# A change to a kernel

A Trainium2 kernel in raw Bass. Each change is traced through the code before it is run; then its result is given, and at the end why.

## The inputs

From the reference program:

~~~python
D_MODEL = 1024
BATCH = 1
SEQ = 512
DEPTH = 1
DEC_BATCH = 1
DEC_SEQ = 32
PAST_LEN = 512
CHUNK = 64
N_META = 16
Q_BLOCK = 128
HEAD_DIM = 64
SB_HEADS = 8
DSA_HEADS = 8
DSA_KV_HEADS = 2
DSA_GROUP = DSA_HEADS // DSA_KV_HEADS
IDX_HEADS = 8
IDX_DIM = 64
TOPK_MAX = 256
ROPE_THETA = 10000.0
N_GROUPS = 4
EXPERTS_PER_GROUP = 8
N_EXPERTS = N_GROUPS * EXPERTS_PER_GROUP
EXPERT_TOPK = 2
EXPERT_DIM = 256
EPS = 1e-6
SB_WIDTH = SB_HEADS * HEAD_DIM
DSA_WIDTH = DSA_HEADS * HEAD_DIM
DSA_KV_WIDTH = DSA_KV_HEADS * HEAD_DIM
SB_SCALE = HEAD_DIM ** -0.5
ATTN_SCALE = HEAD_DIM ** -0.5
IDX_SCALE = IDX_DIM ** -0.5
IDX_W_SCALE = IDX_HEADS ** -0.5
IN_SPLIT_SIZES = (SB_WIDTH, SB_WIDTH, SB_WIDTH, DSA_WIDTH, DSA_KV_WIDTH, DSA_KV_WIDTH,
                  IDX_HEADS * IDX_DIM, IDX_DIM, IDX_HEADS, D_MODEL, D_MODEL)
IN_SPLITS = tuple(sum(IN_SPLIT_SIZES[:i + 1]) for i in range(len(IN_SPLIT_SIZES) - 1))
IN_COLS = sum(IN_SPLIT_SIZES)
_drawn_inputs = setup_inputs
def setup_inputs(seed: int = 0) -> dict:
    key = jax.random.key(seed)
    ks = jax.random.split(key, 24)
    f32 = jnp.float32
    nrm = lambda k, shape, scale: scale * jax.random.normal(k, shape, f32)
    return {
        'x_prompt': nrm(ks[0], (BATCH, SEQ, D_MODEL), 1.0),
        'x_sample': nrm(ks[1], (DEC_BATCH, DEC_SEQ, D_MODEL), 1.0),
        'cache_sb_k': nrm(ks[2], (DEPTH, DEC_BATCH, PAST_LEN, SB_HEADS, HEAD_DIM), 1.0),
        'cache_sb_v': nrm(ks[3], (DEPTH, DEC_BATCH, PAST_LEN, SB_HEADS, HEAD_DIM), 1.0),
        'cache_dsa_k': nrm(ks[4], (DEPTH, DEC_BATCH, PAST_LEN, DSA_KV_HEADS, HEAD_DIM), 1.0),
        'cache_dsa_v': nrm(ks[5], (DEPTH, DEC_BATCH, PAST_LEN, DSA_KV_HEADS, HEAD_DIM), 1.0),
        'cache_idx_k': nrm(ks[6], (DEPTH, DEC_BATCH, PAST_LEN, IDX_DIM), 1.0),
        'meta_tokens': nrm(ks[7], (N_META, D_MODEL), 1.0),
        'norm1_g': 1.0 + nrm(ks[8], (DEPTH, D_MODEL), 0.02),
        'w_in': nrm(ks[9], (DEPTH, D_MODEL, IN_COLS), D_MODEL ** -0.5),
        'dsa_q_norm_g': 1.0 + nrm(ks[10], (DEPTH, HEAD_DIM), 0.02),
        'dsa_k_norm_g': 1.0 + nrm(ks[11], (DEPTH, HEAD_DIM), 0.02),
        'w_sb_branch': nrm(ks[12], (DEPTH, SB_WIDTH, D_MODEL), SB_WIDTH ** -0.5),
        'w_dsa_branch': nrm(ks[13], (DEPTH, DSA_WIDTH, D_MODEL), DSA_WIDTH ** -0.5),
        'w_out': nrm(ks[14], (DEPTH, D_MODEL, D_MODEL), D_MODEL ** -0.5),
        'norm2_g': 1.0 + nrm(ks[15], (DEPTH, D_MODEL), 0.02),
        'w_group': nrm(ks[16], (DEPTH, D_MODEL, N_GROUPS), D_MODEL ** -0.5),
        'w_router': nrm(ks[17], (DEPTH, D_MODEL, N_EXPERTS), D_MODEL ** -0.5),
        'w_gate': nrm(ks[18], (DEPTH, N_EXPERTS, D_MODEL, EXPERT_DIM), D_MODEL ** -0.5),
        'w_up': nrm(ks[19], (DEPTH, N_EXPERTS, D_MODEL, EXPERT_DIM), D_MODEL ** -0.5),
        'w_down': nrm(ks[20], (DEPTH, N_EXPERTS, EXPERT_DIM, D_MODEL), EXPERT_DIM ** -0.5),
    }
def setup_inputs(seed=0):
    import zlib
    import numpy as np
    out = dict(_drawn_inputs(seed))
    spreads = {}
    factors = {'dsa_q_norm_g': 4.143, 'dsa_k_norm_g': 2.784}
    for name, (base, spread) in spreads.items():
        noise = np.random.default_rng([zlib.crc32(name.encode()), seed]).standard_normal(out[name].shape)
        drawn = base * np.exp(spread * noise) if base else spread * noise
        out[name] = __import__('jax').numpy.asarray(drawn.astype(out[name].dtype))
    for name, factor in factors.items():
        out[name] = (out[name] * factor).astype(out[name].dtype)
    return out
~~~

## The kernel

This version passes the check below. Parts that the changes do not touch are left out, as marked.

~~~python
from contextlib import ExitStack
import numpy as np
import concourse.bass as bass
from concourse import mybir
F32 = mybir.dt.float32
I32 = mybir.dt.int32
ACT = mybir.ActivationFunctionType
ALU = mybir.AluOpType
AX = mybir.AxisListType
P = 128
D = 1024
KT = D // P
# ... lines 13 to 95 left out
SBJ = sb_jobs()
NSB = len(SBJ)
ZB, LB = 3, 2
def sums_done(i):
    return sum(j["ends"] for j in SBJ[:i])
# ... lines 101 to 162 left out
def build(nc, a, out):
    ctx = ExitStack()
    with ctx:
# ... lines 166 to 175 left out
        hreg = sb("hreg", NT * D)
# ... lines 177 to 368 left out
        pv_done = sem("pv_done")
        acc_free = sem("acc_free")
# ... lines 371 to 379 left out
        gd_ready = sem("gd_ready")
        gd_free = sem("gd_free")
# ... lines 382 to 665 left out
        def _(pe):
# ... lines 667 to 843 left out
            def gate_products(count):
                for _ in range(count):
# ... lines 846 to 849 left out
                    if k == 0:
                        if cb % 4 == 0 and g == 0:
                            chunk_arrived(pe, 6 + cb // 4)
                        if job >= 2:
                            pe.wait_ge(gd_free, job - 1)
# ... lines 855 to 857 left out
                    if k == KT - 1:
                        last.then_inc(gd_ready, 1)
            pe.wait_ge(sq_zero, 1)
            pe.wait_ge(pj_free_act, emptied(PJ, "act", J_B - 1))
            pe.wait_ge(pj_free_dve, emptied(PJ, "dve", J_B - 1))
            pe.wait_ge(tr_free_act, emptied(TR, "act", T_X2 - 1))
            pe.wait_ge(relu_ready, len(IXJ))
            pe.wait_ge(cache_v_in, 32)
            def scores(i):
                j = SBJ[i]
                if i:
                    pe.wait_ge(beta_ready, i)
                if j["kind"] == "main":
                    for u in range(2):
                        hp = slice(64 * u, 64 * u + 64)
                        last = nc.tensor.matmul(bank[u][:, 0:j["n"]], sqT[hp, j["b"], P * j["t"]:P * (j["t"] + 1)],
                                                skT[hp, j["b"], 0:j["n"]], start=True, stop=True)
                else:
                    q0 = TAIL_Q if j["kind"] == "tail" else N_PROMPT
                    for g in range(NPAIR):
                        gp = slice(DEC * g, DEC * (g + 1))
                        for u in range(2):
                            hp = slice(64 * u, 64 * u + 64)
                            keys = skT[hp, g, 0:TAIL_Q] if j["kind"] == "tail" else ksT[hp, g, :]
                            q = sqT[hp, g, q0:q0 + DEC]
                            nc.tensor.matmul(bank[u][gp, 0:j["n"] - DEC], q, keys, start=True, stop=True)
                            last = nc.tensor.matmul(bank[3 - u][gp, 0:DEC], q, skT[hp, g, q0:q0 + DEC], start=True, stop=True)
                last.then_inc(z_ready, 1)
            def weights_turned(i):
                j = SBJ[i]
                pe.wait_ge(w_ready, 2 * i + 2)
                if i:
                    pe.wait_ge(wT_copied, i)
                for u in range(2):
                    for k in range(min(j["n"] // P, 4)):
                        last = nc.tensor.transpose(bank[4 + u][:, P * k:P * (k + 1)], zb[:, i % ZB, u, P * k:P * (k + 1)], ident)
                if j["kind"] != "main":
                    p0, rest = (TAIL0, N_TAIL) if j["kind"] == "tail" else (0, DEC)
                    for u in range(2):
                        last = nc.tensor.matmul(bank[2][p0:p0 + rest, P * u:P * (u + 1)],
                                                zb[:, i % ZB, u, PAST:PAST + rest], ident, start=True, stop=True,
                                                skip_group_check=True)
                last.then_inc(wT_ready, 1)
            def values_weighed(i):
                j = SBJ[i]
                pe.wait_ge(wT_copied, i + 1)
                if sums_done(i):
                    pe.wait_ge(acc_free, max(1, sums_done(i) - 1))
                if j["kind"] == "main":
                    acc = bank[2 + j["b"] % 2].rearrange("p (t q) -> p t q", t=4)
                    for k in range(4):
                        for u in range(2):
                            h = 2 * j["b"] + u
                            w = wT[:, u, 0:1536].rearrange("p (t c) -> p t c", t=4)[:, k:4, P * k:P * (k + 1)] if k < 3 else \
                                wT[:, u, 1536:1664].rearrange("p (t c) -> p t c", t=1)
                            last = nc.tensor.matmul(acc[64 * u:64 * u + 64, k:4, :], svP[:, k, HD * h:HD * (h + 1)], w,
                                                    start=k == 0, stop=k == 3, skip_group_check=True)
                else:
                    tail = j["kind"] == "tail"
                    acc = bank[3][:, 0:P] if tail else bank[3][:, P:2 * P]
                    for k in range(5):
                        for g in range(NPAIR):
                            for u in range(2):
                                h = 2 * g + u
                                cols = slice(DEC * g, DEC * (g + 1))
                                if k < 4:
                                    v, w = (svP if tail else svC)[:, k, HD * h:HD * (h + 1)], wT[:, u, P * k:P * (k + 1)][:, cols]
                                else:
                                    r = slice(TAIL0, TAIL0 + N_TAIL) if tail else slice(0, DEC)
                                    v, w = svP[r, NT - 1, HD * h:HD * (h + 1)], wTx[r, u, cols]
                                last = nc.tensor.matmul(acc[64 * u:64 * u + 64, cols], v, w, start=k == 0 and g == 0,
                                                        stop=True, skip_group_check=True)
                last.then_inc(pv_done, 1)
            for i in range(NSB + 3):
                if i < NSB:
                    scores(i)
                gate_products(GATE_FILL[i][0])
                if i >= 3 and SBJ[i - 3]["ends"]:
                    values_weighed(i - 3)
                if 0 <= i - 2 < NSB:
# ... lines 938 to 945 stand in the diff
                    lo, hi = FG[g]
                    pe.wait_ge(gd_free, job - 1)
                    if job == 16:
                        chunk_arrived(pe, 8)
                    if job >= 32 and cb % 4 == 0 and g == 0:
                        chunk_arrived(pe, 10 + cb // 4)
                    if job < 32:
                        w, c0, rhs = chunk_at[8].rearrange("p (k c) -> p k c", k=4), P * cb, osbT
                    else:
                        w, c0, rhs = chunk8(10 + cb // 4), P * (cb % 4), xT
                    kt = w.shape[1]
                    for k in range(kt):
                        last = nc.tensor.matmul(bank[6 + job % 2][:, 0:hi - lo], w[:, k, c0:c0 + P], rhs[:, k, lo:hi],
                                                start=k == 0, stop=k == kt - 1)
                        if k == kt - 1:
                            last.then_inc(gd_ready, 1)
                        yield
            filler = branch_products()
            def fill(count):
                for _ in range(count):
                    next(filler)
# ... lines 967 to 972 stand in the diff
                        for kv in range(2):
                            last = nc.tensor.matmul(o[64 * kv:64 * (kv + 1)], dvP[:, kb, 64 * kv:64 * kv + 64],
                                                    pTb[:, 4 * kv:4 * kv + 4, P * kb:P * (kb + 1)],
                                                    start=kb == 0, stop=True, skip_group_check=True)
                    pe.wait_ge(dvm_in, 16 * NH)
                    for g in range(4):
                        for kv in range(2):
                            last = nc.tensor.matmul(o[64 * kv:64 * (kv + 1), g, :], dvM[:, 4 * kv + g, :], pTx[:, 2, :],
                                                    start=False, stop=True, skip_group_check=True)
                else:
                    o = bank[3][:, 0:P].rearrange("p (b u q) -> p b u q", b=2, u=2)
                    for kb in range(NCB + 1):
                        for u in range(2):
                            for kv in range(2):
                                if kb < NCB:
                                    v = dvC[:, kb, 64 * kv:64 * kv + 64]
                                    w = pTb[:, u, P * kb + 64 * kv:P * kb + 64 * kv + 64]
                                else:
                                    v = dvP[0:DEC, NT - 1, 64 * kv:64 * kv + 64]
                                    w = pTx[0:DEC, u, 64 * kv:64 * kv + 64]
                                last = nc.tensor.matmul(o[64 * kv:64 * (kv + 1), :, u, :], v,
                                                        w.rearrange("p (b q) -> p b q", b=2),
                                                        start=kb == 0 and u == 0, stop=True, skip_group_check=True)
                last.then_inc(pvd_done, 1)
            for i in range(NDJ + 2):
                if i < NDJ:
                    t, b = DSA_JOBS[i]
                    if i >= 1:
                        pe.wait_ge(lb_ready, i)
                    if t < 3:
                        for u in range(2):
                            hp = slice(64 * u, 64 * u + 64)
                            last = nc.tensor.matmul(bank[2 * u][:, 0:KEYS[t]],
                                                    dqT[hp, b, N_META + P * t:N_META + P * (t + 1)],
                                                    dkiT[hp, b // 2, 0:KEYS[t]], start=True, stop=True)
                    else:
                        def extra(u):
                            hp = slice(64 * u, 64 * u + 64)
                            if t == 3:
                                o = bank[1][:, 0:N_META] if u == 0 else bank[1][:, 512 - N_META:512]
                                return nc.tensor.matmul(o, dqT[hp, b, N_META + P * t:N_META + P * (t + 1)],
                                                        dkiT[hp, b // 2, 0:N_META], start=True, stop=True)
                            for g in range(NPAIR):
                                gp = slice(DEC * g, DEC * (g + 1))
                                o = bank[1][gp, 0:DEC] if u == 0 else bank[1][gp, 512 - DEC:512]
                                ins = nc.tensor.matmul(o, dqT[hp, g, N_PROMPT:N_ROWS],
                                                       dkiT[hp, g // 2, N_PROMPT:N_ROWS], start=True, stop=True)
                            return ins
                        extra(0).then_inc(x0_done, 1)
                        for g in range(1 if t == 3 else NPAIR):
                            for u in range(2):
                                hp = slice(64 * u, 64 * u + 64)
                                if t == 3:
                                    nc.tensor.matmul(bank[2 * u], dqT[hp, b, N_META + P * t:N_META + P * (t + 1)],
                                                     dkiT[hp, b // 2, N_META:N_PROMPT], start=True, stop=True)
                                else:
                                    nc.tensor.matmul(bank[2 * u][DEC * g:DEC * (g + 1), :], dqT[hp, g, N_PROMPT:N_ROWS],
                                                     dkiC[hp, g // 2, :], start=True, stop=True)
                        pe.wait_ge(x0_done, sum(e[0] >= 3 for e in DSA_JOBS[:i + 1]))
                        last = extra(1)
                    last.then_inc(lg_ready, 1)
                if ends_tile(i - 2):
                    weigh_values(i - 2)
                fill(BRANCH_FILL[i][0])
                m = i - 1
                if 0 <= m < NDJ:
                    t, b = DSA_JOBS[m]
                    pe.wait_ge(pn_ready, m + 1)
                    if m >= 1:
                        pe.wait_ge(pT_copied, m)
                    if ends_tile(m - 1):
                        pe.wait_ge(oT_copied, sum(ends_tile(e) for e in range(m)))
                    for u in range(2):
                        n0 = N_META if t < 3 else (0 if u == 0 else N_META if t == 3 else DEC)
                        for kb in range(min(t + 1, NCB)):
                            last = nc.tensor.transpose(bank[4 + u][:, P * kb:P * (kb + 1)],
# ... lines 1049 to 1054 stand in the diff
                            x0 = 512 if u == 0 else 0
                            last = nc.tensor.matmul(bank[3][0:DEC, P * u:P * (u + 1)], Lb[:, m % DR, u, x0:x0 + DEC],
                                                    ident, start=True, stop=True)
                    last.then_inc(pT_ready, 1)
                fill(BRANCH_FILL[i][1])
            chunk_arrived(pe, 9)
            pe.wait_ge(oT_copied, NT)
            for cb in range(8):
                for g in range(2):
                    by_width(chunk_at[9].rearrange("p (k c) -> p k c", k=4), odsaT, cb, FG[g])
            pe.wait_ge(merged_ready, 16)
            chunk_arrived(pe, 12)
            chunk_arrived(pe, 13)
            pe.wait_ge(wr_ready, 1)
            def output_part(i, c, k0, k1):
                c0, n = columns(ORDER[i])[0][2], J_WO[i] + c
                if k0 == 0:
                    pj_wait_free(pe, n)
                for k in range(k0, k1):
                    last = nc.tensor.matmul(bank[n % 4], merged[:, k, c0:c0 + P], chunk8(12 + c)[:, k, :],
                                            start=k == 0, stop=k == KT - 1)
                if k1 == KT:
                    last.then_inc(pj_ready, 1)
            def output_sample():
                pj_wait_free(pe, pj[0])
                b = bank[pj[0] % 4]
                for k in range(KT):
                    for g in range(4):
                        last = nc.tensor.matmul(b[DEC * g:DEC * (g + 1), 0:256], merged[:, k, N_PROMPT:N_ROWS],
                                                chunk8(12 + g // 2)[:, k, 256 * (g % 2):256 * (g % 2 + 1)],
                                                start=k == 0, stop=k == KT - 1)
                last.then_inc(pj_ready, 1)
            def h_turned(i, h):
                r = TOK[ORDER[i]]
                if h == 0:
                    pe.wait_ge(h_half, i + 1)
                else:
                    pe.wait_ge(h_ready, i + 1)
                x = X[0:r, ORDER[i], 512 * h:512 * (h + 1)]
                tr_job([(x[:, P * j:P * (j + 1)], ident[0:r, 0:r]) for j in range(4)], r)
            def routed(i, h):
                r, n = TOK[ORDER[i]], J_RT[i]
                pe.wait_ge(tr_free_act, emptied(TR, "act", T_X2 + 2 * i + h))
                if h == 0:
                    pj_wait_free(pe, n)
                for k in range(4 * h, 4 * h + 4):
                    last = nc.tensor.matmul(bank[n % 4][0:r, 0:36], x2T[:, i % 2, k, 0:r], wr[:, k, :], start=k == 0,
                                            stop=k == KT - 1)
                if h == 1:
                    last.then_inc(pj_ready, 1)
            def places(i):
                pe.wait_ge(marks_ready, i + 1)
                if i:
                    nc.tensor.matmul(bank[6][:, NE * i:NE * (i + 1)], nones, earlier[:, i, :], start=True, stop=True,
                                     skip_group_check=True)
                nc.tensor.matmul(bank[6][:, NE * i:NE * (i + 1)], stri, marks[:, i, :], start=i == 0, stop=True,
                                 skip_group_check=True).then_inc(pos_ready, 1)
            def entries(i, v0=0, v1=3):
                r = TOK[ORDER[i]]
                pe.wait_ge(slots_ready, 2 * i + (1 if v1 == 1 else 2))
                j = i % 2
                for c in range(2):
                    last = nc.tensor.matmul(bank[7][:, NE * v0:NE * v1], slot_at[0:r, j, c, :],
                                            val_at[j][0:r, c, v0:v1, :].rearrange("p v e -> p (v e)"),
                                            start=i == 0 and c == 0, stop=i == NT - 1 and c == 1, skip_group_check=True)
                last.then_inc(idx_part, 1)
            def keep_busy(count):
                for _ in range(count):
                    nc.tensor.matmul(bank[2][:, 0:256], ident, cst[:, 0:256], start=True, stop=True)
            output_sample()
            for i in range(1, NT):
                output_part(i, 0, 0, 2)
                if i == 1:
                    h_turned(0, 0)
                h_turned(i - 1, 1)
                output_part(i, 0, 2, 4)
                if i >= 2:
                    entries(i - 2)
                output_part(i, 0, 4, 6)
                for h in range(2):
# ... lines 1135 to 1251 left out
        def _(act):
# ... lines 1253 to 1354 left out
            def gates_copied(upto):
                while gates[0] < upto:
# ... lines 1357 to 1359 left out
                    nc.scalar.activation(gsb[cb][:, lo:hi], bank[6 + gates[0] % 2][:, 0:hi - lo], ACT.Copy)\
                        .then_inc(gd_free, 1)
                    gates[0] += 1
            for i in range(NSB + 3):
                if i < NSB:
# ... lines 1365 to 1378 left out
                if i >= 3 and SBJ[i - 3]["ends"]:
                    j = SBJ[i - 3]
                    act.wait_ge(pv_done, sums_done(i - 2))
# ... lines 1382 to 1389 left out
                    nc.scalar.activation(dst, src, ACT.Copy).then_inc(acc_free, 1)
                if 0 <= i - 2 < NSB:
                    j = SBJ[i - 2]
                    act.wait_ge(wT_ready, i - 1)
                    if sums_done(i - 2):
                        act.wait_ge(pv_done, sums_done(i - 2))
# ... lines 1396 to 1407 left out
            def branches_copied(upto):
                while jobs_copied[0] < 16 + upto:
# ... lines 1410 to 1414 left out
                    nc.scalar.activation(dst, bank[6 + job % 2][:, 0:hi - lo], ACT.Copy).then_inc(gd_free, 1)
# ... lines 1416 to 1532 left out
        def _(pool):
# ... lines 1534 to 1584 left out
            for i in range(NSB):
# ... lines 1586 to 1591 left out
            pool.wait_ge(pv_done, sums_done(NSB))
# ... lines 1593 to 1677 left out
        def _(dve):
# ... lines 1679 to 1842 left out
            suffix_sums(NSB - 1)
# ... lines 1844 to 2136 left out
~~~

## The check

Each version is built for the chip and then run in the instruction-level simulator with its race detector on. The run must end, and the outputs must be finite and agree with the reference within bounds. A version can fail by a data race, a semaphore race, a deadlock, NaN or inf, wrong values, a read of memory that it has not written, or a refusal by the build. The simulator fills memory that was never written with NaN and refuses most reads of bytes that still belong to an earlier tile.

## Change 1, to the kernel above

~~~diff
--- before.py
+++ after.py
@@ -938,8 +938,7 @@
                     weights_turned(i - 2)
                 gate_products(GATE_FILL[i][1])
             assert gates[0] == 2 * 8 * KT
-            pe.wait_ge(acc_free, sums_done(NSB))
-            pe.wait_ge(gd_free, 16)
+            pe.wait_ge(acc_free, sums_done(NSB) - 1)
             def branch_products():
                 for job in range(16, 48):
                     cb, g = job // 2 % 8, job % 2
@@ -967,6 +966,7 @@
             def weigh_values(m):
                 t = DSA_JOBS[m][0]
                 pe.wait_ge(pT_copied, m + 1)
+                pe.wait_ge(acc_free, sums_done(NSB))
                 if t < NT - 1:
                     o = bank[3].rearrange("p (g q) -> p g q", g=4)
                     for kb in range(t + 1):
@@ -1049,6 +1049,7 @@
                                                        Lb[:, m % DR, u, n0 + P * kb:n0 + P * (kb + 1)], ident)
                     if t < NT - 1:
                         if ends_tile(m):
+                            pe.wait_ge(acc_free, sums_done(NSB))
                             last = nc.tensor.transpose(bank[3][:, 0:P], pmeta[:, t % 2].rearrange("p h c -> p (h c)"), ident)
                     else:
                         for u in range(2):
~~~

### Trace

1. Hunks.
 - Hunk 1: before the DSA part on PE, `pe.wait_ge(acc_free, sums_done(NSB))` drops to `sums_done(NSB) - 1`, and `pe.wait_ge(gd_free, 16)` goes. Touched: banks 2 and 3 (accumulators), banks 6 and 7 (gate jobs), and whatever the ACT copies write.
 - Hunk 2: `weigh_values` gains the full `acc_free` wait before bank 3.
 - Hunk 3: the `pmeta` transpose into `bank[3][:, 0:P]` gains the same wait; the `else` branch into `bank[3][0:DEC, ...]` does not.

2. Which accumulator is still open after the lower wait? Main sums use `bank[2 + j["b"] % 2]`; tail and sample both use bank 3. The line `pe.wait_ge(acc_free, max(1, sums_done(i) - 1))` permits one outstanding sum. The `max(1, ...)` suits the two bank-3 jobs first, then b = 0, 1, 2, 3 in banks 2, 3, 2, 3. With six sums, that makes sum 5 bank 2 and sum 6 bank 3. The order itself comes from `sb_jobs()`, which is left out. ACT copies them in order, each with `.then_inc(acc_free, 1)`, so `acc_free` 5 means bank 2 is free and bank 3 may still be in the sixth copy.

3. DSA job 0 on PE. For t < 3 the outputs are `bank[2 * u]`, so banks 0 and 2; for t >= 3 bank 1 as well. Bank 2 is covered by value 5. Banks 0 and 1 last held the last `scores`; PE already waited `w_ready` 2*NSB, then `wT_copied` NSB, before the last `values_weighed`, and the weights derive from those scores. No conflict is visible there.

4. Bank 3 in DSA. `weigh_values` waits 6, and the `pmeta` transpose waits 6. Does the unguarded `else` branch (t = NT-1) hit bank 3 early? It follows `pe.wait_ge(pn_ready, m + 1)`. If that tile's job is late, an earlier tile end has already waited 6. The job order and the producer of `pn_ready` are left out. A softmax would pass through ACT, whose queue is strict FIFO with the sixth copy ahead. Nothing printed makes this fail.

5. The gate banks after the removed `gd_free` 16. Job 16 takes `bank[6 + job % 2]` = bank 6 and waits `gd_free` >= 15, so jobs 0 to 14 are copied, including job 14, the last bank-6 user. Job 17 takes bank 7 and waits 16, so job 15 is out. Job 47 waits 46. The banks stay covered by `pe.wait_ge(gd_free, job - 1)`.

6. What else did the full `acc_free` wait order? The branch products for jobs 16 to 31 have `rhs = osbT` and read `rhs[:, k, lo:hi]` for k = 0 to 3. The attention sums are carried out by `nc.scalar.activation(dst, src, ACT.Copy).then_inc(acc_free, 1)`. The `dst` lines are left out, but `osbT`, with four k blocks matching the four head pairs, is the SB branch operand that these sums must fill. Its block k = 3 is then the sixth copy.

7. Does another wait stand before job 16? The generator starts at `fill(BRANCH_FILL[i][0])`. At i = 0 the PE program is: wait `acc_free` 5, logits of job 0, `lg_ready`, then the fill. `ends_tile(-2)` should select nothing. Job 16 waits only `gd_free` 15 and `chunk_arrived(pe, 8)`. The second fill, `BRANCH_FILL[0][1]`, has no transposes before it because m = -1. The new waits of hunks 2 and 3 lie in later iterations. So job 16 at k = 3 can read the last pair's rows while ACT still copies them, or before it starts.

8. Could the other waits close this by accident? `gd_free` is also an ACT increment; a fifteenth gate copy placed after the sixth accumulator copy would order them. `gates_copied` calls are not printed. At i = 1 PE waits `lb_ready` 1, which might carry ACT order too, but that is after both fills of i = 0. The amounts in `BRANCH_FILL` are left out: 16*4 + 16*8 = 192 steps spread over NDJ + 2 iterations of two fills. If the first iteration gets four or more, k = 3 of job 16 falls there. Filling PE while job 0's softmax runs is the purpose of the filler, so a nonempty first entry is likely.

9. Deadlock check: `acc_free` reaches 6 from the ACT loop, whose sixth copy waits for `pv_done` 6, already issued by PE. The added waits cannot cycle.

10. Weighing: banks 2, 3, 6 and 7 look covered, while the `osbT` read lost a printed guard. The forecast is a race between ACT's last copy and a PE read of `osbT`. The remaining doubt is the unseen placement of the gate copies and the first fill counts.

Verdict before the run: it fails with a data race (chance of passing: 33 in 100).

### Result

The version failed with a data race.

~~~text
RaceCondition: Single-core race (core 0)
READ(hreg) without proper synchronization with prior op WRITE(hreg) which is Activation instruction #158, but this READ is only synchronized with Activation instructions through #157.
Prior Instruction I-4214 : ACT Activation wait:S[pv_done]>=6 out=[dt.float32@hreg_set+1680:[[5120, 128], [1, 512]]] in=[dt.float32@quad_set+1536:[[2048, 128], [1, 512]], 0, 1, 0] func=ActivationFunctionType.Copy  update:S[acc_free]++1
Current Instruction I-1689 :  PE Matmult out=[dt.float32@pair67_set:[[1024, 128], [1, 272]]] in=[dt.float32@hreg_set+1696:[[5120, 128], [1, 272]], dt.float32@ring_w_set+3072:[[8192, 128], [1, 128]]] start_tensor_calc=False stop_tensor_calc=True tile_size=(128, 128) tile_position=(0, 0)  update:S[gd_ready]++1
~~~

## Trying a fix

Steps 6 and 7 found it: Activation #158 writes block 3 of `osbT` at `hreg_set+1680`; job 16's last product reads from 1696, covered only through #157. A full `acc_free` wait belongs before that product. The unguarded bank-3 `else` branch of step 4 gets it too.

~~~diff
--- before.py
+++ after.py
@@ -955,4 +955,6 @@
                     kt = w.shape[1]
                     for k in range(kt):
+                        if job == 16 and k == kt - 1:
+                            pe.wait_ge(acc_free, sums_done(NSB))
                         last = nc.tensor.matmul(bank[6 + job % 2][:, 0:hi - lo], w[:, k, c0:c0 + P], rhs[:, k, lo:hi],
                                                 start=k == 0, stop=k == kt - 1)
@@ -1053,4 +1055,5 @@
                             last = nc.tensor.transpose(bank[3][:, 0:P], pmeta[:, t % 2].rearrange("p h c -> p (h c)"), ident)
                     else:
+                        pe.wait_ge(acc_free, sums_done(NSB))
                         for u in range(2):
                             x0 = 512 if u == 0 else 0
~~~

Job 16 now waits for the sixth copy before its k = 3 product, and every later branch product follows on PE. The copy waits for the last `pv_done`, issued earlier, so no cycle appears. What remains is a left-out engine that relied, through `lg_ready`, on the removed `gd_free` or full `acc_free` wait; its own semaphores likely cover it. Chance of passing: 85 in 100.

The patched version passed the check.

The run confirms that the wait before job 16's k = 3 product closes the reported race; the patched version was not run on a chip. The patch cures the fault and keeps the lowered wait, giving up the overlap of that product with the sixth copy. The wait in the `else` branch was not tested alone: the message does not report that branch, and whether it needs a wait rests on left-out code.

## Why change 1 failed

The deciding rule is in the Trainium skill's page "Trainium Architecture — The Big Picture": engines run in parallel and are ordered only by semaphores. In the passing kernel `pe.wait_ge(acc_free, sums_done(NSB))`, ahead of the generator, protected this read. Change 1 leaves the read unordered, so a chip could read stale `osbT` values; that was not run.

The trace in hindsight. The forecast was right, and by the true cause. Steps 6 and 7 decided it. The count of 192 filler steps holds (16*4 + 16*8). Step 6 rested on the unprinted `dst`, step 2 on the unprinted job order, and step 8 on the unprinted `BRANCH_FILL` and gate copy placement. The message settles that the last copy comes from bank 3, that it lands in the block read, and that the gate copies job 16 waits for do not order it. It does not show how many steps the first fill holds. The `else` branch doubt of step 4 is not reported, and the patched version, which guards that branch as well, does not settle it.

To carry over. When a wait is lowered, removed or moved later, list everything that the instructions it counted read and write, not only the PSUM banks they free; here they also write `osbT`. Then find the first use of each that no other wait orders, including work issued through a generator.
